# A change to a kernel

A Trainium2 kernel in raw Bass. Each change is traced through the code before it is run; then its result is given, and at the end why.

## The inputs

From the reference program:

~~~python
D_MODEL = 1024
BATCH = 1
SEQ = 256
DEPTH = 2
GRID_W = 64
CTX_LEN = 256
EPS = 1e-6
ROPE_THETA = 10000.0
Q_BLOCK = 128
FOURIER_WIDTH = D_MODEL // 4
FOURIER_GROUPS = 4
FOURIER_GROUP_DIM = FOURIER_WIDTH // FOURIER_GROUPS
DIFF_WIDTH = D_MODEL - FOURIER_WIDTH
DIFF_HEAD_DIM = 64
DIFF_V_DIM = 2 * DIFF_HEAD_DIM
DIFF_HEADS = DIFF_WIDTH // DIFF_V_DIM
IN_WIDTH_EVEN = 3 * DIFF_WIDTH + FOURIER_WIDTH
ATTN_SCALE = DIFF_HEAD_DIM ** -0.5
LAMBDA_STD = 0.1
CONV_WIDTH = 31
D_FF = -(-8 * D_MODEL // (3 * 256)) * 256
HEAD_DIM = 64
CONV_CH = 256
CONV_WIDTH_2 = 3
HGRN_HEADS = 4
HGRN_DK = 64
HGRN_DV = 64
HGRN_QK = HGRN_HEADS * HGRN_DK
HGRN_WIDTH = HGRN_HEADS * HGRN_DV
CHUNK = 64
FOX_HEADS = 8
FOX_WIDTH = FOX_HEADS * HEAD_DIM
MIX_WIDTH = CONV_CH + HGRN_WIDTH + FOX_WIDTH
MIX_IN_SIZES = (CONV_CH, CONV_CH, CONV_CH,
                HGRN_QK, HGRN_QK, HGRN_WIDTH, HGRN_WIDTH,
                FOX_WIDTH, FOX_WIDTH, FOX_WIDTH, FOX_HEADS)
D_FF_2 = 2816
def setup_inputs(seed=0):
    out = dict(first_inputs(seed))
    for name, value in second_inputs(seed + 1).items():
        if name != "x":
            out[name + "_2"] = value
    return out
def setup_inputs(seed=0):
    import zlib
    import numpy as np
    out = dict(_drawn_inputs(seed))
    spreads = {}
    factors = {'ev_lambda_q2': 8.0,
     'od_pw1_b': 6.774,
     'od_dw_b': 3.988,
     'od_ln_b': 5.133,
     'od_pw2_b': 3.319,
     'ffn1_norm_2': 3.728,
     'hgrn_out_gain_2': 7.802,
     'fox_q_gain_2': 8.0,
     'fox_k_gain_2': 8.0,
     'ffn2_norm_2': 5.632}
    for name, (base, spread) in spreads.items():
        noise = np.random.default_rng([zlib.crc32(name.encode()), seed]).standard_normal(out[name].shape)
        drawn = base * np.exp(spread * noise) if base else spread * noise
        out[name] = __import__('jax').numpy.asarray(drawn.astype(out[name].dtype))
    for name, factor in factors.items():
        out[name] = (out[name] * factor).astype(out[name].dtype)
    return out
~~~

## The kernel

This version passes the check below. Parts that the changes do not touch are left out, as marked.

~~~python
from contextlib import ExitStack
import numpy as np
import concourse.bass as bass
from concourse import mybir
F32 = mybir.dt.float32
F32R = mybir.dt.float32r
U8 = mybir.dt.uint8
ALU = mybir.AluOpType
ACT = mybir.ActivationFunctionType
AX = mybir.AxisListType
P = 128
D = 1024
KD = D // P
T = 2
S = T * P
FF = 2816
KF = FF // P
NC = KF // 2
HALF = 256
# ... lines 20 to 25 left out
GRID_W, ROPE_THETA, HD = 64, 10000.0, 64
# ... lines 27 to 64 left out
class Counts:
# ... lines 66 to 68 left out
    def sem(self, name):
        name = SEMAPHORE.get(name, name)
# ... lines 71 to 73 left out
    def up(self, name, key=0, step=1):
        assert (name, key) not in self.table, (name, key)
        shared = SEMAPHORE.get(name, name)
        self.n[shared] = self.n.get(shared, 0) + step
        self.table[name, key] = self.n[shared]
        return self.sem(name), step
    def at(self, name, key=0):
        return self.sem(name), 1 if self.known is None else self.known[name, key]
def row_tiles(w):
    return w.rearrange("(k p) n -> p k n", p=P)
def weight_slabs(A):
    slabs, first, dense = [], {}, []
    up0 = 2 * len(COLS5) + len(DOWN0)
    down1 = up0 + 2 * NC
    up1 = down1 + NC
    up2 = up1 + 8 + 4
    behind = {7: [(0, 2, s) for s in range(4)], 9: [(0, 3, s) for s in range(4)]}
    behind.update({down1 + s + RING: units for s, units in enumerate(DOWN_ADA)})
    behind.update({up1 + 2 * c + RING: units for c, units in enumerate(CONV_ADA)})
    for d, p in ((up0, 0), (up2, 2)):
        behind.update({d + 2 * c + 1 + RING: units for c, units in enumerate(FFN_ADA[p])})
    def add(parts, split=True):
        slabs.append((len(dense) if split else None, parts))
        if split:
            dense.append(len(slabs) - 1)
            for unit in behind.get(len(dense) - 1, ()):
                ada(*unit)
    def up_slab(wa, ca, wb, cb, half):
        va, vb = row_tiles(wa), row_tiles(wb)
        ks = slice(4 * half, 4 * half + 4)
        def parts(slot):
            v = slot[:, :].rearrange("p (k n) -> p k n", k=4)
            return [(v[:, :, 0:HALF], va[:, ks, ca:ca + HALF]), (v[:, :, HALF:CH], vb[:, ks, cb:cb + HALF])]
# ... lines 107 to 112 left out
    def down(name, w):
        first[name] = len(dense)
        for s in range(w.shape[0] // (2 * P)):
            down_slab(w, s)
# ... lines 117 to 158 left out
    chunks("up0", NC, A["ffn_w1"][0, :, :], 0, A["ffn_w3"][0, :, :], 0)
    down("down1", A["ffn_w2"][0, :, :])
    chunks("up1", 4, A["od_pw1_w"][0, :, :], 0, A["od_pw1_w"][0, :, :], D)
    down("down2", A["od_pw2_w"][0, :, :])
    chunks("up2", NC, A["ffn_w1"][1, :, :], 0, A["ffn_w3"][1, :, :], 0)
    down("down3", A["ffn_w2"][1, :, :])
    p = 3
    for l in range(2):
        for kind in ("ffn1", "mix", "ffn2"):
            if kind == "mix":
# ... lines 169 to 175 left out
                down(f"down{p}", A["w_mix_out_2"][l, :, :])
            else:
                w = A[f"{kind}_w_in_2"][l, :, :]
                chunks(f"up{p}", NC, w, 0, w, FF)
                p += 1
                down(f"down{p}", A[f"{kind}_w_out_2"][l, :, :])
# ... lines 182 to 188 left out
FFN_ADA = {0: [[next(_QUARTERS) for _ in range(n)] for n in (1, 1, 1, 2, 1, 1, 2, 1, 1, 2, 1)]}
DOWN_ADA = [[next(_QUARTERS) for _ in range(n)] for n in (1, 1, 1, 1, 1, 1, 1, 1, 0, 0, 0)]
CONV_ADA = [[next(_QUARTERS) for _ in range(n)] for n in (0, 1, 1, 0)]
FFN_ADA[2] = [[next(_QUARTERS) for _ in range(n)] for n in (0, 1, 0, 1, 0, 1, 0, 1, 0, 0, 0)]
ADA_HALVES = [(l, m, h) for l, m in ((0, 2), (0, 3), (0, 5), (1, 0), (1, 1), (1, 3), (1, 4), (1, 2), (1, 5))
              for h in range(2)]
def halves_of(units):
    done = [(l, m, s // 2) for l, m, s in units if s % 2]
    return [u for u in done if u[1] in (2, 5)], [u for u in done if u[1] not in (2, 5)]
ADA = [(0, m) for m in range(6)] + [(1, m) for m in (0, 1, 3, 4, 2, 5)]
DOWNS = [(4, 0), (NC, 1), (4, 0), (NC, 1), (NC, None), (4, None), (NC, None), (NC, None), (4, None), (NC, None)]
SHIFTED = {0: (0, 2), 1: (1, 0), 2: (1, 2)}
# ... lines 201 to 206 stand in the diff
        for g in jobs:
            yield from g
    it = run()
    def step(n=1):
        for _ in range(n):
            next(it, None)
    return step
def program(nc, A, out, known):
    ctx = ExitStack()
    with ctx:
        counts = Counts(nc, ctx, known)
        up, at = counts.up, counts.at
        used_bytes = [-(-nc.sbuf_base // 32) * 32]
        def tile_at(name, shape, offset, dt=F32):
            return nc.alloc_sbuf_tensor_at(name, list(shape), dt, offset=offset)
# ... lines 222 to 230 left out
        scr_at = used_bytes[0]
        XTh = place("XTh", [P, KD, S], F32R)
        XTl = place("XTl", [P, KD, S], F32R)
        tmp_at = used_bytes[0]
        XN = place("XN", [P, T, D])
        FULL = place("FULL", [P, KD, S])
# ... lines 237 to 242 stand in the diff
        IDENT = place("IDENT", [P, P])
        COLS = place("COLS", [P, A["cols"].shape[1]])
        CS = place("CS", [P, KD, 32])
        MODS = place("MODS", [P, 2, 4, KD])
        MODC = place("MODC", [P, 2, KD])
        cst_at = used_bytes[0]
# ... lines 249 to 251 left out
        HID = place("HID", [P, T, HALF])
# ... lines 253 to 261 left out
        bank = [ctx.enter_context(nc.psum_tensor(f"bank{b}", [P, 512], F32)) for b in range(8)]
        acc = [[bank[4 + 2 * t + n] for n in range(2)] for t in range(T)]
        tok = [slice(t * P, (t + 1) * P) for t in range(T)]
        ROW = tile_at("ROW", [P, D], gate_at + 8192)
        UROW = tile_at("UROW", [P, T, 2560], ht_at)
        P0 = [tile_at(f"P0_{j}", [P, 2 * S], ht_at + 2048 * j) for j in range(2)]
        P1 = [tile_at(f"P1_{j}", [P, 2 * S], ht_at + (4096, 10240)[j]) for j in range(2)]
        AT = [tile_at(f"AT_{j}", [P, 4, P], ht_at + 12288 + 2048 * j) for j in range(2)]
        CTXh = tile_at("CTXh", [P, KD, S], ht_at + 20480, F32R)
        CTXl = tile_at("CTXl", [P, KD, S], ht_at + 28672, F32R)
        OROW = tile_at("OROW", [P, T, DW], ht_at + 20480)
        ZT = tile_at("ZT", [P, 2, S], ht_at + 26624)
        WB = tile_at("WB", [P, 2, P], ht_at + 28672)
        OSQ = tile_at("OSQ", [P, P], ht_at + 29696)
        U1 = tile_at("U1", [P, 2, 2 * S], ht_at + 32768)
        OT = tile_at("OT", [P, 4, S], ht_at + 32768)
        CX = tile_at("CX", [P, T, D], ht_at + 36864)
        QT = tile_at("QT", [P, HEADS1, S], ht_at + 36864)
        ROPE = tile_at("ROPE", [P, T, 2, 32], ht_at + 43008)
        LQ = tile_at("LQ", [P, 4, HD], ht_at + 43520)
        KT = [tile_at(f"KT{i}", [P, 2, 2 * S], (gate_at + 4096, tmp_at + 12288, row_at)[i]) for i in range(3)]
        TURNED = [tile_at(f"turned{n}", [P, T, 4, 32], row_at + 1024 * n) for n in range(4)]
        CROW = tile_at("CROW", [P, T, 2 * DW], tmp_at)
        DFT = tile_at("DFT", [P, T, 2 * S], cst_at)
        CCM = tile_at("CCM", [P, 2, P], cst_at + 4096)
        B1 = tile_at("B1", [P, 2 * D], ht_at)
        UR = tile_at("UR", [P, T, D], ht_at + 8192)
        WH = tile_at("WH", [P, 2, D], ht_at + 16384)
        ZR = tile_at("ZR", [P, 4, T, HALF], ht_at + 24576)
        ZI = [tile_at(f"ZI{j}", [P, T, HALF], ht_at + 32768 + 2048 * j) for j in range(2)]
        ZP = [tile_at(f"ZP{j}", [P, T, HALF], ht_at + 36864 + 2048 * j) for j in range(2)]
        B2 = tile_at("B2", [P, D], ht_at + 40960)
# ... lines 294 to 299 left out
        UM = tile_at("UM", [P, T, MIX_IN - FOX_H], ht_at)
        QKT = tile_at("QKT", [P, 8, S], ht_at + 26624)
        PZ, PX, PA, PB, PM, PN = (tile_at(f"hg_p{n}", [P, 2, S], ht_at + 26624 + 2048 * n) for n in range(6))
        YR = tile_at("YR", [P, T, DW], ht_at + 34816)
        Q2, K2 = tile_at("hg_Q2", [P, 2, S], ht_at + 40960), tile_at("hg_K2", [P, 2, S], ht_at + 43008)
        EX, TM = (tile_at(f"hg_e{n}", [P, 2, S], row_at + 2048 * n) for n in range(2))
        QKa, QKb, EXP = (tile_at(f"hg_qk{n}", [P, 2, S], ht_at + 34816 + 2048 * n) for n in range(3))
# ... lines 307 to 316 left out
        CU = tile_at("CU", [P, T, HALF], gate_at + 4096)
        CUT = tile_at("CUT", [P, 2, S + 4], gate_at + 6144)
        CBT = tile_at("CBT", [P, 2, S], gate_at + 8256)
# ... lines 320 to 352 left out
        def tensor_engine(pe):
# ... lines 354 to 357 left out
            def three(dst, xh, xl, wh, wl, start, stop):
                pe.matmul(dst, xh, wh, start=start, stop=False)
                pe.matmul(dst, xh, wl, start=False, stop=False)
                return pe.matmul(dst, xl, wh, start=False, stop=stop)
# ... lines 362 to 423 left out
            def x_products(d, half, ks, c):
                r = d % RING
                for k in ks:
# ... lines 427 to 469 left out
            def heads(n, b):
                src, o = (UROW, n * HALF) if n < 3 else (CROW, (n - 3) // 2 * HALF) if n % 2 == 0 else \
                    (UROW, DW + (n - 3) // 2 * HALF)
                for h in range(2):
                    for t in range(T):
                        last = pe.transpose(b[:, h * S + t * P:h * S + (t + 1) * P], src[:, t, o + h * P:o + (h + 1) * P],
# ... lines 476 to 480 left out
            def diff_scores(u):
# ... lines 482 to 484 left out
                for c in range(2):
                    cs = slice(c * HD, (c + 1) * HD)
# ... lines 487 to 614 left out
            def fourier_rows(t, m):
                r = ready(first["down0"])
                for n in range(2):
                    kk = 2 * DOWN0[0] + n
                    sh, sl = XTh[:, kk, tok[t]], XTl[:, kk, tok[t]]
                    cols = slice(n * D + m * 512, n * D + m * 512 + 512)
# ... lines 621 to 671 left out
            def down(p, xh, xl, late, order=None, before=None, after=None, head=None):
                nslab, d = DOWNS[p][0], first[f"down{p}"]
# ... lines 674 to 693 left out
                for s in range(1 if p == 0 else 0, nslab - 3):
                    ready(d + s)
                    if before:
                        before(s)
                    if head is not None and s == 0:
                        products(s, 1)
                        head()
# ... lines 701 to 704 left out
                    if late is not None and s == 0:
                        late()
                    if after:
                        after(s)
                for s in range(nslab - 3, nslab):
                    ready(d + s)
                    if before:
                        before(s)
                    last = products(s, 0)
                    if p == 0 and s == 1:
                        late()
# ... lines 716 to 755 left out
            def first_chunks(p, between, after):
                d = first[f"up{p}"]
                def products(c, half, t):
                    r = (d + 2 * c + half) % RING
                    for k in range(4):
                        if (c, t, k) == (1, 0, 2):
                            pe.wait_ge(*at("lo", d + 2 * c + half))
                        kk = 4 * half + k
                        last = three(bank[2 * c + t][:, :], XTh[:, kk, tok[t]], XTl[:, kk, tok[t]],
                                     hi[r][:, k * CH:(k + 1) * CH], lo[r][:, k * CH:(k + 1) * CH], kk == 0, kk == KD - 1)
                    return last
                for c in range(2):
                    for half in range(2):
                        if c == 0:
                            ready(d + half)
                            columns_ready(p, 0, half)
                        else:
                            pe.wait_ge(*at("hi", d + 2 + half))
                            pe.wait_ge(*at("lo_first", d + 2 + half))
                        products(c, half, 0)
                        if (c, half) == (1, 0):
                            turn(p, 1)
                            after()
                for c in range(2):
                    if c == 0:
                        columns_ready(p, 1, 0)
                    products(c, 0, 1).then_inc(*up("used", d + 2 * c))
                    if c:
                        between()
                    else:
                        columns_ready(p, 1, 1)
                    products(c, 1, 1).then_inc(*up("used", d + 2 * c + 1))
            def x_groups(c):
                return [(bank[2 * (c % 2) + t], XTh, XTl, t) for t in range(T)]
            def ffn(p):
                f, d = FFNS[p], first[f"up{p}"]
                def turn_chunk(c, b):
                    pe.wait_ge(*at("hidden", (f, c, 1)))
                    if c:
                        pe.wait_ge(*at("ht_lo", (f, c - 1)))
                    for k in range(2):
                        for t in range(T):
                            last = pe.transpose(b[:, k * S + t * P:k * S + (t + 1) * P], HID[:, t, k * P:(k + 1) * P],
                                                IDENT[:, :])
                    last.then_inc(*up("hid_turned", (f, c)))
                def ada_sums(c):
                    gates, shifts = halves_of(FFN_ADA[p][c - 2])
                    for l, mod, h in gates:
                        pe.wait_ge(*(at("added", (p, 1)) if h else at("xt_lo", (p, 1, 1))))
                        half_gate(l, mod, h, bank[5 + h])
                    for l, mod, h in shifts:
# ... lines 807 to 820 stand in the diff
                def turn_bank_free():
                    pe.wait_ge(*at("ht_lo", (f, NC - 2)))
# ... lines 823 to 830 stand in the diff
                if p in SHIFTED:
# ... lines 832 to 839 stand in the diff
            def last_pair():
                pe.wait_ge(*at("diff_out", N - 1))
                turn_pair(2, bank[3])
            down(0, XTh, XTl, last_pair, DOWN0, before_w_out)
            ffn(0)
            def forward(c):
# ... lines 846 to 866 left out
            def taps():
                pe.wait_ge(*at("tap_in", 4))
                for cs in range(2):
                    for q in range(4):
                        rows = slice(32 * q, 32 * q + TAPS)
# ... lines 872 to 874 left out
            first_chunks(1, taps, lambda: None)
# ... lines 876 to 885 left out
            def inverse_last():
# ... lines 887 to 889 left out
                for n, (row, part, src, made) in enumerate(last):
                    pe.wait_ge(*made)
                    m = pe.matmul(bank[6][:, :], INV[0:FREQ + row, part, :], src.rearrange("p o n -> p (o n)"), start=(n == 0),
# ... lines 893 to 932 left out
            down(2, XTh, XTl, None, before=before_pw2, head=last_pairs)
# ... lines 934 to 941 left out
            def hgrn_turn(l):
                pe.wait_ge(*at("um_act", (l, 0)))
                pe.wait_ge(*at("um_dve", (l, 0)))
                for n, o in enumerate((o_hq, o_hf)):
# ... lines 946 to 950 left out
            def hgrn_products(l, i, lhs, rhs, b):
                for h in range(HG_H):
                    for t in range(T):
                        part = slice((h % 2) * HD, (h % 2 + 1) * HD)
# ... lines 955 to 958 left out
            def hgrn_cross(l, b):
                for h in range(HG_H):
                    part = slice((h % 2) * HD, (h % 2 + 1) * HD)
# ... lines 962 to 990 left out
            def conv_turn(l, n, b):
                for k in range(2):
                    for t in range(T):
                        src = CU[:, t, k * P:(k + 1) * P] if n == 0 else UM[:, t, o_cb + k * P:o_cb + (k + 1) * P]
                        last = pe.transpose(bank[b][:, k * S + t * P:k * S + (t + 1) * P], src, IDENT[:, :])
                last.then_inc(*up("c3_rows", (l, n)))
            def fox_scores(l, i):
                b0 = 2 if i % 2 else 4
                places = [(t, (t + 1) * P, 0 if t else 2 * P) for t in (1, 0)]
                for t, n, o in places:
                    for x in range(2):
                        part = slice(64 * x, 64 * x + HD)
# ... lines 1003 to 1006 left out
                for t, n, o in places:
                    for x in range(2):
                        rows, one = slice(64 * x, 64 * x + 64), 2 * i + x
# ... lines 1010 to 1036 left out
            def mix(p):
# ... lines 1038 to 1105 left out
                e, sums = first[f"down{p + 1}"], sums_of(p + 1)
# ... lines 1107 to 1161 left out
        def scalar_engine(act):
            def split(d):
# ... lines 1164 to 1169 left out
                act.activation(hi[r][:, :], raw[g % RAW][:, :], ACT.Copy).then_inc(*up("hi", d))
            def ada_row(h, b):
                act.wait_ge(*at("ada_turned", (0, 3, h)))
                act.wait_ge(*at("ada_used", (0, 4, 2 * h + 1)))
                act.activation(ROW[0:98, h * CH:(h + 1) * CH], b[0:98, :], ACT.Copy).then_inc(*up("row", (0, 4, h)))
# ... lines 1175 to 1177 left out
            def high(name, i, dst, src, made):
                act.wait_ge(*made)
                act.activation(dst, src, ACT.Copy).then_inc(*up(name, i))
# ... lines 1181 to 1188 left out
            def squares(n, src, loaded):
                act.wait_ge(*at(loaded))
                for t in range(T):
                    o = 2 * n + t
                    act.activation(junk, src[:, t, :], ACT.Square, accum_out=ST[:, o:o + 1]).then_inc(*up("sq_in", (n, t)))
# ... lines 1194 to 1196 left out
            def first_row(mod, h):
# ... lines 1198 to 1200 left out
                act.activation(ROW[0:98, mod * CH:(mod + 1) * CH], bank[2 + 2 * h + mod][0:98, :],
                               ACT.Copy).then_inc(*up("row", (0, mod, h)))
# ... lines 1203 to 1220 left out
            def from_x(c):
# ... lines 1222 to 1224 left out
                if c == 1:
                    act.activation(UROW[:, 0, a:a + HALF], b[:, 0:HALF], ACT.Copy)
                    last = act.activation(UROW[:, 0, b2:b2 + HALF], b[:, HALF:CH], ACT.Copy)
                else:
                    last = act.activation(UROW[:, 0, a:a + CH], b[:, :], ACT.Copy)
                last.then_inc(*up("uc_act", (c, "x")))
            def from_ctx(c):
                o = COLS5[c][0] - DW
                act.wait_ge(*at("used", d + 2 * c + 1))
                act.activation(CROW[:, 0, o:o + CH], bank[2][:, :], ACT.Copy).then_inc(*up("uc_act", (c, "c")))
            def heads(n, b):
                i = (n - 3) // 2
                dst, scale = (QT[:, 2 * n:2 * n + 2, :], HD ** -0.5) if n < 3 else                     (KT[i][:, :, S:2 * S], 1.0) if n % 2 else (KT[i][:, :, 0:S], 1.0)
                act.wait_ge(*at("heads_turned", n))
                act.activation(dst, b[:, :].rearrange("p (h s) -> p h s", h=2), ACT.Copy,
# ... lines 1240 to 1248 left out
            for n, name in enumerate(("ev_lambda_q1", "ev_lambda_k1", "ev_lambda_q2", "ev_lambda_k2")):
# ... lines 1250 to 1287 left out
            def diff_turn(u):
# ... lines 1289 to 1292 left out
                act.activation(AT[j][:, :, :], bank[(6, 2)[j]][:, :].rearrange("p (k q) -> p k q", k=4),
                               ACT.Copy).then_inc(*up("diff_at", u))
# ... lines 1295 to 1305 left out
            def four(step):
                b = bank[7]
                if step < 2:
                    act.wait_ge(*at("four_t", step))
                    act.activation(U1[:, step, :], b[:, :], ACT.Copy).then_inc(*up("four_u", step))
                elif step == 2:
                    act.wait_ge(*at("four_c"))
                    act.activation(ZT[:, :, :], b[:, :].rearrange("p (m s) -> p m s", m=2), ACT.Copy).then_inc(*up("four_z"))
# ... lines 1314 to 1353 left out
            def turn(p, t):
# ... lines 1355 to 1357 left out
                for h in range(2):
                    ks = slice(4 * h, 4 * h + 4)
# ... lines 1360 to 1369 left out
                    high("xt_hi", (p, t, h), XTh[:, ks, tok[t]], FULL[:, ks, tok[t]], made)
            def down(p, late, after=None):
                nslab, d = DOWNS[p][0], first[f"down{p}"]
                if p < 9:
                    table(ACT.Sqrt, (p, "sqrt"))
                for s in range(nslab - 3):
                    if late is not None and s == 0:
                        late()
                    split(d + s + RING)
                    if after:
                        after(s)
                rows(p, 0)
                if two_first(p):
                    split(d + nslab - 3 + RING)
                if p < 9:
                    turn(p, 0)
                if not two_first(p):
                    split(d + nslab - 3 + RING)
                split(d + nslab - 2 + RING)
                if two_first(p):
                    split(d + nslab - 1 + RING)
                rows(p, 1)
            def first_chunk(p):
# ... lines 1393 to 1402 left out
                if p in FFNS:
                    table(ACT.Silu, (p, "silu"))
                split(d + RING)
            def ffn(p):
                f, d = FFNS[p], first[f"up{p}"]
                def turn_chunk(c, b):
# ... lines 1409 to 1414 stand in the diff
                        if p not in SHIFTED:
                            act.wait_ge(*at("rstd2", p))
                        if p == 0:
                            bias_rows(0, 5)
                            act.wait_ge(*at("added", (0, 1)))
                            bias_rows(1, 2)
                        elif p == 2:
                            act.wait_ge(*at("added", (1, 1)))
# ... lines 1423 to 1429 stand in the diff
                                       scale=1.0 if p in SHIFTED else ST[:, t:t + 1]).then_inc(*up("gated_ffn", (f, c, t)))
                    split(d + 2 * c + 1 + RING)
                if p == 2:
                    act.wait_ge(*at("added", (p, 1)))
# ... lines 1434 to 1440 stand in the diff
                act.wait_ge(*at("conv_rows", c))
                act.activation(CV[:, t, c * HALF:(c + 1) * HALF], bank[6][:, t * HALF:(t + 1) * HALF], ACT.Copy,
                               accum_out=LN[:, t, c:c + 1]).then_inc(*up("conv_row", (c, t)))
            d = first["up1"]
            for c in range(4):
                if c == 0:
# ... lines 1447 to 1455 left out
                if c == 0:
                    act.wait_ge(*at("tap_freq"))
                    for q in range(4):
                        act.activation(WH[0:FREQ, :, q * HALF:(q + 1) * HALF],
                                       bank[4 + q][0:FREQ, :].rearrange("p (c n) -> p c n", c=2),
                                       ACT.Copy).then_inc(*up("tap_row", q))
# ... lines 1462 to 1499 left out
            down(2, None)
# ... lines 1501 to 1509 left out
            def conv_turn(l, n, b):
                act.wait_ge(*at("c3_rows", (l, n)))
                act.wait_ge(*at("c3_pad"))
                dst = (CUT[:, :, 2:2 + S], CBT[:, :, :])[n]
                act.activation(dst, bank[b][:, :].rearrange("p (k s) -> p k s", k=2),
                               ACT.Copy).then_inc(*up("c3_turned", (l, n)))
# ... lines 1516 to 1526 left out
            def fox_turn_p(l, i):
# ... lines 1528 to 1530 left out
                act.activation(FT[0][:, :], bank[6][:, 0:3 * P], ACT.Copy).then_inc(*up("fox_pa", (l, i)))
# ... lines 1532 to 1541 left out
            def mix(p):
# ... lines 1543 to 1549 left out
                act.activation(SG[:, 0, :], bank[7][:, 0:S], ACT.Copy).then_inc(*up("fox_zrow", l))
# ... lines 1551 to 1554 left out
                act.activation(PZ[:, :, :], bank[5][:, :].rearrange("p (k s) -> p k s", k=2),
                               ACT.Copy).then_inc(*up("hg_z", l))
# ... lines 1557 to 1574 left out
                act.activation(NCT[:, :], bank[7][:, 0:S], ACT.Copy, scale=-1.0).then_inc(*up("fox_high", l))
# ... lines 1576 to 1608 left out
                for odd in range(2):
                    act.activation(HX[:, 2 * odd:2 * odd + 2, :], bank[2 + odd][:, 0:S].rearrange("p (h s) -> p h s", h=2),
                                   ACT.Copy).then_inc(*up("hg_cross", (l, odd)))
# ... lines 1612 to 1619 left out
                for t in range(T):
                    last = act.activation(K1[:, t, :], bank[t][:, S:S + HALF], ACT.Copy)
# ... lines 1622 to 1641 left out
                down(p + 1, None)
# ... lines 1643 to 1646 left out
        def vector_engine(dve):
# ... lines 1648 to 1680 left out
            def ada_quarter(l, mod, s):
# ... lines 1682 to 1685 left out
                if s % 2 == 0:
# ... lines 1687 to 1691 left out
                    else:
                        before = ADA_HALVES[i - 2]
                        dve.wait_ge(*at("gate_sum" if before[1] in (2, 5) else "ada_turned", before))
# ... lines 1695 to 1703 left out
            def half_mods(l, mod, h, b):
                n, ks = (0, 1, None, 2, 3)[mod], slice(4 * h, 4 * h + 4)
# ... lines 1706 to 1708 left out
                dve.tensor_reduce(MODS[:, l, n, ks], b[:, :].rearrange("p (k n) -> p k n", k=4), AX.X,
                                  ALU.add).then_inc(*up("mods", (l, mod, h, "rows")))
                dve.wait_ge(*at("mods", (l, mod, h, "rows")))
                if n % 2 == 0:
                    dve.tensor_tensor(MODS[:, l, n, ks], MODS[:, l, n, ks], bias, ALU.add).then_inc(
# ... lines 1714 to 1716 left out
                dve.tensor_tensor(MODS[:, l, n, ks], MODS[:, l, n, ks], bias, ALU.add).then_inc(*up("mods", (l, mod, h, "sum")))
                dve.wait_ge(*at("mods", (l, mod, h, "sum")))
                dve.scalar_tensor_tensor(out=MODS[:, l, n, ks], in0=MODS[:, l, n, ks], scalar=1.0, in1=gain[:, ks], op0=ALU.add,
# ... lines 1720 to 1725 left out
            def first_mods(mod, h):
                name, ks, b = ("first", "second")[h], slice(4 * h, 4 * h + 4), bank[2 + 2 * h + mod]
# ... lines 1728 to 1736 left out
                dve.tensor_tensor(MODC[:, mod, ks], sums[:, :, 1], bias, ALU.add).then_inc(*up("modc", (mod, name)))
                dve.tensor_tensor(MODS[:, 0, mod, ks], sums[:, :, 0], bias, ALU.add).then_inc(*up("mods", (0, mod, name, 0)))
                if mod == 1:
                    dve.wait_ge(*at("mods", (0, mod, name, 0)))
                    dve.scalar_tensor_tensor(out=MODS[:, 0, mod, ks], in0=MODS[:, 0, mod, ks], scalar=1.0, in1=col("mix0")[:, ks],
# ... lines 1742 to 1746 left out
            def low(name, i, dst, src, h, made):
                dve.wait_ge(*made)
                dve.tensor_tensor(dst, src, h.bitcast(F32), ALU.subtract).then_inc(*up(name, i))
            def columns_of(name, banks, pairs, gains, shifts, h, l, k0=0, key=lambda i: i, between=None):
                for i in pairs:
                    b = bank[banks[i % len(banks)]]
                    dve.wait_ge(*at(f"{name}_turned", key(i)))
                    for k in (2 * i, 2 * i + 1):
                        src = b[:, (k % 2) * S:(k % 2 + 1) * S]
                        if shifts is not None:
                            m = dve.tensor_scalar(FULL[:, k, :], src, gains[:, k:k + 1], shifts[:, k:k + 1], ALU.mult, ALU.add)
                        else:
                            m = dve.tensor_copy(FULL[:, k, :], src)
# ... lines 1760 to 1762 left out
                    ks = slice(k0 + 2 * i, k0 + 2 * i + 2)
                    low(f"{name}_lo", key(i), l[:, ks, :], FULL[:, 2 * i:2 * i + 2, :], h[:, ks, :], at(f"{name}_hi", key(i)))
            def normed(n, src, dst, loaded):
                for t in range(T):
# ... lines 1767 to 1771 left out
                    dve.tensor_scalar(dst[:, t, :], src[:, t, :], st, None, ALU.mult).then_inc(*up("xn_in", (n, t)))
# ... lines 1773 to 1778 left out
            def x_low(i):
                ks = slice(2 * i, 2 * i + 2)
                low("x_lo", i, XTl[:, ks, :], FULL[:, ks, :], XTh[:, ks, :], at("x_hi", i))
# ... lines 1782 to 1809 left out
            def rotate(c, cc):
# ... lines 1811 to 1820 left out
                for dst, u, v in ((TURNED[0], x1, cos), (TURNED[1], x2, sin), (TURNED[2], x1, sin), (TURNED[3], x2, cos)):
                    last = dve.tensor_tensor(dst[:, :, :, :], u, v, ALU.mult)
# ... lines 1823 to 1947 left out
            def o_low(i):
                k = 2 * (i % 2)
                ks = slice(2 * i, 2 * i + 2)
                low("o_lo", i, XTl[:, ks, :], OT[:, k:k + 2, :], XTh[:, ks, :], at("o_hi", i))
# ... lines 1952 to 1986 left out
            def residual(p, t):
# ... lines 1988 to 1996 left out
                else:
                    dve.wait_ge(*at("used", first[f"down{p}"] + DOWNS[p][0] - 1))
                for n in range(2):
                    if (p, t, n) == (9, 1, 1):
                        last.then_inc(*up("left_added"))
                        dve.wait_ge(*at("used", first["down9"] + NC - 1))
                    cols = slice(n * 512, n * 512 + 512)
                    src = sums_of(p)[t][n][:, :]
                    if gate is None:
                        half = 0.5 if DOWNS[p][0] == NC else 1.0
                        last = dve.scalar_tensor_tensor(out=X[:, t, cols], in0=src, scalar=half, in1=X[:, t, cols],
                                                        op0=ALU.mult, op1=ALU.add)
                    else:
                        last = dve.tensor_tensor(XN[:, t, cols], src, GATE[:, gate, cols], ALU.mult)
# ... lines 2011 to 2033 left out
            def turn(p, t):
                for h in range(2) if p not in SHIFTED else ():
                    b = turn_bank(p, t, h)
                    ks = slice(4 * h, 4 * h + 4)
                    dve.wait_ge(*at("turned", (p, t, h)))
                    last = dve.tensor_tensor(FULL[:, ks, tok[t]], b[:, :].rearrange("p (k s) -> p k s", k=4),
                                             col(GAINS[p])[:, ks].unsqueeze(2).broadcast_to([P, 4, P]), ALU.mult)
                    last.then_inc(*up("full", (p, t, h)))
                for h in range(2):
                    ks = slice(4 * h, 4 * h + 4)
                    low("xt_lo", (p, t, h), XTl[:, ks, tok[t]], FULL[:, ks, tok[t]], XTh[:, ks, tok[t]],
                        at("xt_hi", (p, t, h)))
            def down(p, late, after=None):
                nslab, d = DOWNS[p][0], first[f"down{p}"]
                for s in range(nslab - 3):
                    if late is not None and s == 0:
                        late()
                    split(d + s + RING)
                    if after:
                        after(s)
                rows(p, 0)
                if p in SHIFTED:
                    split(d + nslab - 3 + RING)
                if p < 9:
                    turn(p, 0)
                if p - 1 in MIXES:
                    rows(p, 1)
                    split(d + nslab - 3 + RING)
                elif two_first(p):
                    if p not in SHIFTED:
                        split(d + nslab - 3 + RING)
                    rows(p, 1)
                    split_second(d + nslab - 1 + RING)
                else:
                    split(d + nslab - 3 + RING)
                    rows(p, 1)
# ... lines 2070 to 2075 left out
                if p not in SHIFTED:
                    dve.wait_ge(*at("std2", p))
                    dve.reciprocal(ST[:, 0:T], ST[:, 0:T]).then_inc(*up("rstd2", p))
                split(d + RING)
            def ffn(p, during=None):
                f, d = FFNS[p], first[f"up{p}"]
# ... lines 2082 to 2087 stand in the diff
                        half_gate(l, mod, h, bank[5 + h])
                    for l, mod, h in shifts:
                        half_mods(l, mod, h, bank[7])
                for c in range(NC):
                    if c == 0:
                        first_chunk(p)
                        if p not in SHIFTED:
# ... lines 2095 to 2101 stand in the diff
                        b = bank[2 * (c % 2) + t]
                        dve.wait_ge(*at("gated_ffn", (f, c, t)))
                        if p in SHIFTED:
                            last = dve.tensor_tensor(HID[:, t, :], SG[:, t, :], b[:, HALF:CH], ALU.mult)
                        else:
# ... lines 2107 to 2112 stand in the diff
                            ada_quarter(*unit)
                if during is not None:
                    during()
                def late():
                    turn_chunk(NC - 1, bank[2])
                def ada_in_down(s):
                    for l, mod, h in halves_of(FFN_ADA[0][NC - 2 + s] if s < 2 else DOWN_ADA[s - 2])[1]:
# ... lines 2120 to 2126 stand in the diff
                c = 3
                cos, sin = (bank[4 + n][0:FREQ, :].rearrange("p (o n) -> p o n", o=T) for n in range(2))
                wc, ws = (WH[0:FREQ, n, c * HALF:(c + 1) * HALF].unsqueeze(1).broadcast_to([FREQ, T, HALF]) for n in range(2))
                dve.wait_ge(*at("conv_freq", (c, 0)))
                dve.wait_ge(*at("conv_zi", c - 1))
                dve.wait_ge(*at("conv_rows", c - 2))
# ... lines 2133 to 2157 left out
            def gate(c):
# ... lines 2159 to 2161 left out
                cs, gs = slice(c * HALF, (c + 1) * HALF), slice(D + c * HALF, D + (c + 1) * HALF)
                for t in range(T):
                    b = bank[2 * (c % 2) + t]
                    dve.tensor_tensor(SG[:, t, :], b[:, HALF:CH], B1[:, gs], ALU.add).then_inc(*up("biased", (c, t, 0)))
                    dve.tensor_tensor(HID[:, t, :], b[:, 0:HALF], B1[:, cs], ALU.add).then_inc(*up("biased", (c, t, 1)))
                for t in range(T):
                    dve.wait_ge(*at("sigmoid", (c, t)))
                    dve.wait_ge(*at("biased", (c, t, 1)))
                    dve.tensor_tensor(UR[:, t, cs], HID[:, t, :], SG[:, t, :], ALU.mult).then_inc(*up("gated", (c, t)))
# ... lines 2171 to 2212 left out
            for h in range(2):
                hs = slice(h * 512, h * 512 + 512)
# ... lines 2215 to 2219 left out
            for k in range(2):
                low("ln_lo", ("block", k), XTl[:, k:k + 1, :], FULL[:, k:k + 1, :], XTh[:, k:k + 1, :], at("ln_hi", ("block", k)))
            for i in range(1, 4):
                low("ln_lo", i, XTl[:, 2 * i:2 * i + 2, :], FULL[:, 2 * i:2 * i + 2, :], XTh[:, 2 * i:2 * i + 2, :],
# ... lines 2224 to 2232 left out
            down(2, gate_here)
# ... lines 2234 to 2334 left out
            def mix(p):
# ... lines 2336 to 2392 left out
                for o in (32, 96):
                    rows = slice(o, o + 32)
# ... lines 2395 to 2452 left out
                low("y_lo", (l, 0), XTl[:, 0:2, :], CBT[:, :, :], XTh[:, 0:2, :], at("y_hi", (l, 0)))
# ... lines 2454 to 2464 left out
                low("y_lo", (l, 1), XTl[:, 2:4, :], bank[4][:, :].rearrange("p (k s) -> p k s", k=2), XTh[:, 2:4, :],
# ... lines 2466 to 2472 left out
                low("y_lo", (l, 2), XTl[:, 4:6, :], bank[2][:, :].rearrange("p (k s) -> p k s", k=2), XTh[:, 4:6, :],
# ... lines 2474 to 2476 left out
                low("y_lo", (l, 3), XTl[:, 6:8, :], bank[3][:, :].rearrange("p (k s) -> p k s", k=2), XTh[:, 6:8, :],
                    at("y_hi", (l, 3)))
                down(p + 1, None)
# ... lines 2480 to 2483 left out
        def gpsimd_engine(pool):
# ... lines 2485 to 2490 left out
                o = (g % 2) * HD
                pool.dma_start(WB[o:o + HD, g // 2, o:o + HD], A["ev_fourier_w"][0, g, :, :]).then_inc(*up("four_w", g, 16))
            pool.wait_ge(*at("o_full", 3))
            for q in range(4):
                pool.dma_start(TAPW[32 * q:32 * q + TAPS, :],
                               A["od_dw_w"][0, :, q * HALF:(q + 1) * HALF]).then_inc(*up("tap_in", q, 16))
# ... lines 2497 to 2508 stand in the diff
                    pool.dma_start(TRI[:, :, :], A["tri"]).then_inc(*up("consts2", 0, 16))
                    pool.dma_start(MASKF[:, :, :], A["masks"]).then_inc(*up("consts2", 1, 16))
                    pool.dma_start(CAUSAL[:, :], A["causal"]).then_inc(*up("consts2", 2, 16))
                    pool.memset(CUT[:, :, 0:2], 0.0).then_inc(*up("c3_pad"))
                    pool.memset(RESET[:, :, :], 1.0).then_inc(*up("reset_ones"))
                    pool.wait_ge(*at("reset_ones"))
                    pool.memset(RESET[:, :, :].rearrange("p k (c n) -> p k c n", n=64)[:, :, :, 0:1],
                                0.0).then_inc(*up("reset"))
                else:
                    pool.wait_ge(*at("added", (5, 1)))
                pool.dma_start(WF[:, :, 0:FOX_H], row_tiles(A["w_mix_in_2"][l, :, :])[:, :, MIX_IN - FOX_H:MIX_IN]).then_inc(
                    *up("small2", (l, 0), 16))
                pool.dma_start(FB[:, :], A["fox_f_bias_2"][l, :].partition_broadcast(P)).then_inc(*up("small2", (l, 1), 16))
# ... lines 2522 to 2527 stand in the diff
                    E2 = (EX, TM)[lv % 2]
                    b2, e2 = blk(BC, 2 * n), blk(E2, 2 * n)
                    anchor = b2[:, :, n - 1:n].broadcast_to([P, 2 * S // (2 * n), n])
                    if lv >= 3:
                        pool.wait_ge(*at("hg_q", (l, lv - 2)))
                    pool.tensor_tensor(e2[:, :, 0:n], anchor, b2[:, :, 0:n], ALU.subtract)
                    pool.tensor_tensor(e2[:, :, n:2 * n], b2[:, :, n:2 * n], anchor,
                                       ALU.subtract).then_inc(*up("hg_dec", (l, lv)))
                    if lv == 2:
# ... lines 2537 to 2542 stand in the diff
                if g >= RAW:
                    freed = slabs[g - RAW][0]
                    if freed is None:
                        l, mod, s = quarter_at[g - RAW]
                        if (l, mod, s // 2) in ADA_HALVES:
                            sp.wait_ge(*at("ada_part", (l, mod, s // 2, 4 * (s % 2) + 3)))
# ... lines 2549 to 2553 left out
                for n, (dst, src) in enumerate(parts(raw[r])):
                    sp.dma_start(dst, src).then_inc(*up(f"landed{r}", (g, n), 16))
# ... lines 2556 to 2671 left out
~~~

## The check

Each version is built for the chip and then run in the instruction-level simulator with its race detector on. The run must end, and the outputs must be finite and agree with the reference within bounds. A version can fail by a data race, a semaphore race, a deadlock, NaN or inf, wrong values, a read of memory that it has not written, or a refusal by the build. The simulator fills memory that was never written with NaN and refuses most reads of bytes that still belong to an earlier tile.

## Change 1, to the kernel above

~~~diff
--- before.py
+++ after.py
@@ -201,6 +201,10 @@
 FFN_GATE = {0: (0, 5), 2: (1, 5)}
 FFNS = {0: 0, 2: 1, 3: 2, 5: 3, 6: 4, 8: 5}
 MIXES = {4: 0, 7: 1}
+BATCHES = ((0, 1, 2), (3, 4, 5), (6, 7, 8), (9, 10))
+MOVED = (2, 3, 5, 6, 8)
+SPLIT_UP = {5: (0, 1), 6: (2,), 8: (3, 4), 9: (5,), 10: (6,)}
+SPLIT_DOWN = {0: (7,), 1: (8,), 4: (9, 10)}
 GAINS = {3: "ffn1_0", 4: "mix2_0", 5: "ffn2_0", 6: "ffn1_1", 7: "mix2_1", 8: "ffn2_1"}
 def background(jobs):
     def run():
@@ -237,6 +241,8 @@
         ht_at = used_bytes[0]
         HTh = place("HTh", [P, KF, S], F32R)
         HTl = place("HTl", [P, KF, S], F32R)
+        BLK = tile_at("BLK", [P, KF, S], ht_at)
+        HTR = tile_at("HTR", [P, KF, S], ht_at + 4 * KF * S)
         gate_at = used_bytes[0]
         GATE = place("GATE", [P, 2, D])
         used_bytes[0] = gate_at + 14592
@@ -807,14 +813,15 @@
                         pe.wait_ge(*at("added", (p, 1)))
                         half_turn(l, mod, h, bank[7])
                 if normed_first(p):
-                    first_chunks(p, lambda: turn_chunk(0, bank[4]), lambda: None)
+                    first_chunks(p, (lambda: None) if p in MOVED else (lambda: turn_chunk(0, bank[4])), lambda: None)
                 else:
                     first_chunk(p)
                 for c in range(2 if normed_first(p) else 1, NC):
                     if c >= 2:
                         pe.wait_ge(*at("hidden", (f, c - 2, 1)))
                     half_chunk(d + 2 * c, 0, x_groups(c))
-                    turn_chunk(c - 1, bank[4])
+                    if p not in MOVED:
+                        turn_chunk(c - 1, bank[4])
                     if p in SHIFTED:
                         ada_sums(c)
                     half_chunk(d + 2 * c + 1, 1, x_groups(c))
@@ -823,8 +830,9 @@
                 def late():
                     turn_chunk(NC - 1, bank[2])
                 def last_hidden(s):
-                    if s == NC - 1:
-                        pe.wait_ge(*at("ht_lo", (f, NC - 1)))
+                    if p in MOVED or s == NC - 1:
+                        pe.wait_ge(*at("ht_hi", (f, s)))
+                        pe.wait_ge(*at("ht_lo", (f, s)))
                 def ada_in_down(s):
                     for l, mod, h in halves_of(FFN_ADA[0][NC - 2 + s] if s < 2 else DOWN_ADA[s - 2])[1]:
                         half_turn(l, mod, h, bank[1])
@@ -832,8 +840,11 @@
                     pe.wait_ge(*at("gate_full", (*FFN_GATE[p], 1)))
                 if p == 0:
                     pe.wait_ge(*at("mods", (1, 1, 0, "full")))
-                down(p + 1, HTh, HTl, late, before=last_hidden, after=ada_in_down if p == 0 else None,
-                     head=turn_bank_free)
+                if p in MOVED:
+                    down(p + 1, HTh, HTl, None, before=last_hidden)
+                else:
+                    down(p + 1, HTh, HTl, late, before=last_hidden, after=ada_in_down if p == 0 else None,
+                         head=turn_bank_free)
             def before_w_out(s):
                 pe.wait_ge(*at("o_hi", DOWN0[s]))
                 pe.wait_ge(*at("o_lo", DOWN0[s]))
@@ -1409,6 +1420,10 @@
                     act.wait_ge(*at("hid_turned", (f, c)))
                     act.activation(HTh[:, 2 * c:2 * c + 2, :], b[:, :].rearrange("p (k s) -> p k s", k=2),
                                    ACT.Copy).then_inc(*up("ht_hi", (f, c)))
+                def moved_high(c):
+                    n = next(i for i, batch in enumerate(BATCHES) if c in batch)
+                    act.wait_ge(*at("ht_moved", (f, n, 3, 3)))
+                    act.activation(HTh[:, 2 * c:2 * c + 2, :], HTR[:, 2 * c:2 * c + 2, :], ACT.Copy).then_inc(*up("ht_hi", (f, c)))
                 for c in range(NC):
                     if c == 0:
                         first_chunk(p)
@@ -1423,7 +1438,10 @@
                             bias_rows(1, 5)
                     else:
                         split(d + 2 * c + RING)
-                        turn_chunk(c - 1, bank[4])
+                        if p not in MOVED:
+                            turn_chunk(c - 1, bank[4])
+                        for n in SPLIT_UP.get(c, ()) if p in MOVED else ():
+                            moved_high(n)
                     act.wait_ge(*at("used", d + 2 * c + 1))
                     for t in range(T):
                         act.activation(SG[:, t, :], bank[2 * (c % 2) + t][:, 0:HALF], ACT.Silu,
@@ -1434,7 +1452,13 @@
                     act.dma_start(GATE[:, 0, :], A["final_g"].partition_broadcast(P)).then_inc(*up("final_in", 0, 16))
                 def late():
                     turn_chunk(NC - 1, bank[2])
-                down(p + 1, late)
+                def moved_in_down(s):
+                    for n in SPLIT_DOWN.get(s, ()):
+                        moved_high(n)
+                if p in MOVED:
+                    down(p + 1, None, moved_in_down)
+                else:
+                    down(p + 1, late)
             down(0, None)
             ffn(0)
             def conv_row(c, t):
@@ -2082,6 +2106,13 @@
                 def turn_chunk(c, b):
                     src = b[:, :].rearrange("p (k s) -> p k s", k=2)
                     low("ht_lo", (f, c), HTl[:, 2 * c:2 * c + 2, :], src, HTh[:, 2 * c:2 * c + 2, :], at("ht_hi", (f, c)))
+                def moved_low(c):
+                    ks = slice(2 * c, 2 * c + 2)
+                    low("ht_lo", (f, c), HTl[:, ks, :], HTR[:, ks, :], HTh[:, ks, :], at("ht_hi", (f, c)))
+                def block_turn(c):
+                    dve.wait_ge(*at("hidden", (f, c, 1)))
+                    dve.transpose(BLK[:, 2 * c:2 * c + 2, :].rearrange("p k (t n) -> p k t n", t=T),
+                                  HID[:, :, :].rearrange("p t (k n) -> p k t n", k=2)).then_inc(*up("ht_blocks", (f, c)))
                 def ffn_mods(c):
                     gates, shifts = halves_of(FFN_ADA[p][c - 2])
                     for l, mod, h in gates:
@@ -2095,7 +2126,10 @@
                             dve.wait_ge(*at("rstd2", p))
                     else:
                         split(d + 2 * c + RING)
-                        turn_chunk(c - 1, bank[4])
+                        if p not in MOVED:
+                            turn_chunk(c - 1, bank[4])
+                        for n in SPLIT_UP.get(c, ()) if p in MOVED else ():
+                            moved_low(n)
                         if p in SHIFTED and c >= 2:
                             ffn_mods(c)
                     for t in range(T):
@@ -2107,6 +2141,8 @@
                             last = dve.scalar_tensor_tensor(out=HID[:, t, :], in0=b[:, HALF:CH], scalar=ST[:, t:t + 1],
                                                             in1=SG[:, t, :], op0=ALU.mult, op1=ALU.mult)
                         last.then_inc(*up("hidden", (f, c, t)))
+                    if p in MOVED:
+                        block_turn(c)
                     split(d + 2 * c + 1 + RING)
                     if p in SHIFTED:
                         for unit in FFN_ADA[p][c]:
@@ -2120,7 +2156,13 @@
                         half_mods(l, mod, h, bank[1])
                     for unit in DOWN_ADA[s]:
                         ada_quarter(*unit)
-                down(p + 1, late, ada_in_down if p == 0 else None)
+                def moved_in_down(s):
+                    for n in SPLIT_DOWN.get(s, ()):
+                        moved_low(n)
+                if p in MOVED:
+                    down(p + 1, None, moved_in_down)
+                else:
+                    down(p + 1, late, ada_in_down if p == 0 else None)
             down(0, None)
             ffn(0)
             def multiply_last():
@@ -2497,12 +2539,27 @@
             pool.dma_start(TAPD[:, :, :], A["tap_turns"]).then_inc(*up("tap_in", 4, 16))
             pool.dma_start(FWD[:, :, :, :, :], A["forward"]).then_inc(*up("conv_const", 0, 16))
             pool.dma_start(INV[:, :, :], A["inverse"]).then_inc(*up("conv_const", 1, 16))
+            def move_blocks(p):
+                f = FFNS[p]
+                for n, batch in enumerate(BATCHES if p in MOVED else ()):
+                    if n:
+                        pool.wait_ge(*at("ht_moved", (f, n - 1, 3, 3)))
+                    pool.wait_ge(*at("ht_blocks", (f, batch[-1])))
+                    ks = slice(2 * batch[0], 2 * batch[-1] + 2)
+                    for a in range(4):
+                        for b in range(4):
+                            src = BLK[32 * a:32 * a + 32, ks, :].rearrange("i k (t n) -> i (k t) n", t=T)
+                            dst = HTR[32 * b:32 * b + 32, ks, :].rearrange("i k (t n) -> i (k t) n", t=T)
+                            pool.dma_start(dst[:, :, 32 * a:32 * a + 32], src[:, :, 32 * b:32 * b + 32]).then_inc(
+                                *up("ht_moved", (f, n, a, b), 16))
+            move_blocks(0)
             pool.wait_ge(*at("added", (1, 1)))
             for h in range(2):
                 pool.dma_start(B1[:, h * D:(h + 1) * D],
                                A["od_pw1_b"][0, h * D:(h + 1) * D].partition_broadcast(P)).then_inc(*up("conv_in", h, 16))
             pool.dma_start(B2[:, :], A["od_pw2_b"][0, :].partition_broadcast(P)).then_inc(*up("conv_in", 2, 16))
             pool.dma_start(ZR[FREQ:FREQ + 1, :, :, :], A["conv_bias"]).then_inc(*up("conv_in", 3, 16))
+            move_blocks(2)
             for l in range(2):
                 if l == 0:
                     pool.wait_ge(*at("rstd2", 3))
@@ -2522,6 +2579,7 @@
                 pool.dma_start(OG[:, :], A["hgrn_out_gain_2"][l, :].partition_broadcast(P)).then_inc(*up("small2", (l, 2), 16))
                 def blk(x, n):
                     return x[:, :, :].rearrange("p k (c n) -> p (k c) n", n=n)
+                move_blocks(3 * l + 3)
                 pool.wait_ge(*at("hg_b", l))
                 for lv in range(1, len(LEVELS)):
                     n = LEVELS[lv]
@@ -2537,6 +2595,7 @@
                         bc = blk(BC, 64)
                         pool.tensor_tensor(blk(TN, 64), bc[:, :, 63:64].broadcast_to([P, 8, 64]), bc,
                                            ALU.subtract).then_inc(*up("hg_tail", l))
+                move_blocks(3 * l + 5)
         def sync_engine(sp):
             for g, (_, parts) in enumerate(slabs):
                 r = g % RAW
~~~

### Trace

1. The hunks in order.
 - Tables: BATCHES, MOVED = (2,3,5,6,8), SPLIT_UP and SPLIT_DOWN.
 - Buffers: BLK at ht_at (the bytes of HTh) and HTR at ht_at + 4*22*256 = ht_at + 22528 (the bytes of HTl).
 - PE: for MOVED it drops `turn_chunk` through bank 4, the `late` turn through bank 2 and `head=turn_bank_free`. `last_hidden` now waits for `ht_hi` and `ht_lo` at every s.
 - ACT: `moved_high` replaces `turn_chunk`, at chunks 5, 6, 8, 9, 10 and down steps 0, 1, 4.
 - DVE: `block_turn` follows the hidden writes, and `moved_low` replaces `turn_chunk`.
 - Pool: `move_blocks` issues 16 DMAs per batch and increments `ht_moved` by 16 each. It is called for 0 (empty), 2, 3, 5, 6 and 8.

2. Is the transpose arithmetic right? `block_turn` reads HID as [128,2,2,128] and writes the same shape. The Trainium skill's VectorE page says this transpose works on independent 32x32 blocks. So BLK[32a+i, k, t, 32b+j] = HID[32a+j, t, 128k+32b+i]. The DMA takes partitions 32a and columns 32b of BLK to partitions 32b and columns 32a of HTR. HTR[32b+i, k, t, 32a+j] is then feature 32b+i of token 32a+j, which is what HTh held. For batch 0, ks = 0:6; for batch 3, ks = 18:22. Each run is 32 floats, and partitions are stepped only in dim 0. Values and shapes agree.

3. Does the overlay destroy live bytes? `moved_high(c)` writes HTh chunk c, which is BLK chunk c, after `ht_moved (f,n,3,3)`. Pool issues batch n only after batch n-1's full count, so that value can be met only when all 16 DMAs of batch n have landed. `moved_low(c)` reads HTR and HTh and writes HTl over HTR in place, after `ht_hi`, so ACT's read of HTR is over. Chunks 3-5 can be in flight while chunk 2 is split, on disjoint bytes. The overlay is sound.

4. Could the new waits form a cycle? At c = 5 ACT waits for batch 0, which needs `ht_blocks (f,2)`, reached by DVE at c = 2. At c = 8 batch 1 needs block 5. At c = 10 batch 2 needs block 8, and DVE has the SG of chunks 8 and 9 already. In down, chunk 7 is made after s = 0, chunk 8 after s = 1, chunks 9 and 10 after s = 4; PE wants chunk 7 at s = 7 and chunk 9 at s = 9. Each precedes its need. Pool calls `move_blocks(3)` before `hg_b` of l = 0, and 5 after the levels, matching program order. No cycle appears.

5. PSUM banks after the removed turns: PE still waits `hidden (f, c-2, 1)` before chunk c refills bank 2*(c%2)+t. For p = 2, banks 5 and 6 carry the gate halves, whose DVE readers end before `gate_full (1,5,1)`, which PE waits for. `sums_of` is not printed, so its banks stay open, but a bank is not needed for what follows.

6. HID reuse. The old DVE reached hidden(c) after `turn_chunk(c-1)`, whose `ht_hi` came after PE's transposes. Now the only reader of HID is DVE's own `block_turn`, on the same strict FIFO, ahead of the next write, with a semaphore wait between them. Nothing is lost here.

7. SG reuse: which wait went with the removed ACT block? SG has one slot per t: ACT writes `SG[:, t, :]` at every chunk and DVE reads it in the hidden product. Before the change, ACT at chunk c ran `turn_chunk(c - 1, bank[4])`, whose first line is `act.wait_ge(*at("hid_turned", (f, c)))`. PE raised that only after `pe.wait_ge(*at("hidden", (f, c, 1)))`. So DVE's reads of SG for c-1 were finished before ACT rewrote SG for c. For MOVED that chain is gone.

8. Does another wait replace it? At c = 1 SPLIT_UP has no entry. ACT runs `split(d + 2 + RING)`, then `act.wait_ge(*at("used", d + 3))`, then writes SG[:, 0, :]. With `first_chunks`, PE's products for slabs d..d+3 wait on splits and columns, and `between` is now an empty lambda; no hidden wait stands there. In the steady state, c = 4: `used d+9` follows PE's `hidden (f, 2, 1)`, which is c-2, while the SG being overwritten is the one of chunk 3. At c = 5 `moved_high(0)` waits for batch 0, which reaches only `ht_blocks (f,2)`, again short of chunk 4. At c = 10 batch 2 reaches block 8, short of 9.

9. Could the weight ring order it indirectly? PE's half 1 of chunk c needs the lo of slab d+2c+1. DVE makes it in chunk c' with 2c'+1+RING = 2c+1. If RING were 2, c' would be c-1 and the split would follow hidden(c-1). But `first_chunks` runs slabs d, d+1, d+2, d+3 for t = 0 and only then returns to slab d for t = 1, where `used` is raised; four slabs must be resident at once, so RING is at least 4. Then c' is at most c-2, which does not cover the read. The landing of ACT's own slab is freed by a lo RAW slabs back; it would cover hidden(c-1) only for RAW = 1. The body of ACT's `split` is left out, so an unseen wait there cannot be ruled out, but its visible purpose is the weight ring.

10. Correction to the scope of step 8: c = 0 is not affected, since the earlier chain through the previous stage ends DVE's SG use. The fault begins at chunk 1 of ffn(2), where ACT's write of SG[:, 0, :] and DVE's read of it for chunk 0 have no order between them. PE may have chunk 1 finished well before DVE multiplies chunk 0, because both chunks use different banks.

11. Weighing. The transpose, the overlay, the DMA counts and the progress of the waits hold. The unguarded rewrite of SG is a write after read across ACT and DVE, in every moved ffn from chunk 1 on. A race detector should meet it in ffn(2), before any output is compared. Wrong values would be a later consequence on some schedules. The forecast is a data race, with the omitted `split` body and the DVE transpose's build rules as the remaining doubt.

Verdict before the run: it fails with a data race (chance of passing: 11 in 100).

### Result

The version failed with a data race.

~~~text
RaceCondition: Single-core race (core 0)
WRITE(SG_77) without proper synchronization with prior op READ(SG_77) which is DVE instruction #575, but this WRITE is only synchronized with DVE instructions through #573.
Prior Instruction I-12131 : DVE TensorTensor wait:S[gated_ffn]>=23 out=[dt.float32@HID_78_set:[[512, 128], [1, 256]]] in=[dt.float32@SG_77_set:[[512, 128], [1, 256]], dt.float32@bank0_set+256:[[512, 128], [1, 256]]] op=AluOpType.mult  update:S[hidden]++1
Current Instruction I-9619 : ACT Activation wait:S[used]>=63 out=[dt.float32@SG_77_set:[[512, 128], [1, 256]]] in=[dt.float32@bank2_set:[[512, 128], [1, 256]], 0, 1, 0] func=ActivationFunctionType.Silu  update:S[gated_ffn]++1
~~~

## Trying a fix

Steps 7 and 8 found this fault. The prior operation, DVE #575, waits for `gated_ffn` 23, the first after ffn(0)'s 22, and reads SG chunk 0, t = 0. ACT's `bank2` write is chunk 1 and has only `used` 63, covering DVE through #573.

~~~diff
--- before.py
+++ after.py
@@ -1444,4 +1444,6 @@
                             moved_high(n)
                     act.wait_ge(*at("used", d + 2 * c + 1))
+                    if p in MOVED and c:
+                        act.wait_ge(*at("ht_blocks", (f, c - 1)))
                     for t in range(T):
                         act.activation(SG[:, t, :], bank[2 * (c % 2) + t][:, 0:HALF], ACT.Silu,
~~~

`ht_blocks` of chunk c-1 follows `hidden (f, c-1, 1)`, so both reads of SG are over before ACT rewrites either slot, in every moved ffn. It also puts the read of HID ahead of the next `gated_ffn`. DVE raises it before anything of chunk c, so no cycle is visible, and the next increment comes after ACT's wait. The remaining risk is a second fault in the overlay, the Pool transfers or a left-out line. Chance of passing: 73 in 100.

The patched version passed the check.

The pass confirms that ordering ACT's SG rewrite behind `ht_blocks (f, c - 1)` is enough for this check; the patched version was not run on a chip. The patch cures the SG fault and keeps the whole change. SG alone needs less: slot 0 now also waits for slot 1's product and the block transpose, giving up that overlap. The same wait orders HID, but no run tested whether HID needed it.

## Why change 1 failed

Before the change, ACT's `hid_turned` wait at chunk c protected SG, because PE raised that count only after `hidden (f, c - 1, 1)`. The deciding rule comes from the message and the Trainium skill's architecture page: engines run in parallel and only semaphores order them. A chip could therefore overwrite SG before DVE reads it (not run).

The trace in hindsight. The trace's forecast was right. Steps 7, 8 and 10 decided it, and the message confirms the place: ffn(2), chunk 1, SG slot 0.

Step 6 says "with a semaphore wait between them. Nothing is lost here". The wait it has in view is missing from the printed lines of the failing version: DVE waits for `hidden` before `block_turn`, but no printed DVE wait reaches `ht_blocks (f, c - 1)` before the next HID write, and `moved_low(0)` at c = 5 reaches block 2 only. Queue order was left to keep that rewrite behind the transpose. The old `ht_hi` wait, behind PE's transposes, did protect HID.

Whether the check would have refused the HID rewrite alone stays open. In the patched version ACT waits for `ht_blocks` before it raises `gated_ffn`, and DVE waits for `gated_ffn` before it writes HID, so one wait orders both buffers.

Step 9 rests on the left-out `split` and the unprinted RING and RAW; the first result settles that they do not cover SG at chunk 1 of ffn(2). Step 5 left `sums_of` open, and the patched version passed without a change there.

To carry over. When a change moves a consumer off one engine's path, list every buffer that the deleted wait chain protected, SG and HID here, and find for each rewrite by another engine than the reader a wait that reaches the last read of the bytes it overwrites. With one slot per t, as here, that is the read of the preceding chunk. Where reader and writer share an engine, as for HID, ask what is left besides queue order.
